# A change to a kernel

A Trainium2 kernel in raw Bass. Each change is traced through the code before it is run; then its result is given, and at the end why.

## The inputs

From the reference program:

~~~python
D_MODEL = 1024
BATCH = 1
SEQ = 512
DEPTH = 1
DEC_BATCH = 8
DEC_SEQ = 4
PAST_LEN = 4096
PAGE_SIZE = 128
CHUNK = 128
D_A = D_MODEL
H_A = 4
DH_A = D_A // H_A
D_RNN = D_MODEL
H_B = 8
BLK_B = D_RNN // H_B
CONV_W = 4
LRU_C = 8.0
N_GROUPS = 4
E_PER_GROUP = 8
N_EXPERTS = N_GROUPS * E_PER_GROUP
D_EXPERT = 256
TOP_K_INNER = 2
EPS = 1e-6
D_IN = 2 * D_A + D_RNN + 2 * D_MODEL
SPLITS = (D_A, 2 * D_A, 2 * D_A + D_RNN, 2 * D_A + D_RNN + D_MODEL)
kernel_name = 'hybrid_gmlp_rglru_hmoe_step'
_drawn_inputs = setup_inputs
def setup_inputs(seed: int = 0) -> dict:
    key = jax.random.key(seed)
    ks = jax.random.split(key, 32)
    f32 = jnp.float32
    nrm = lambda k, shape, scale: jax.random.normal(k, shape, f32) * scale
    a_c = jax.random.uniform(ks[10], (DEPTH, D_RNN), f32, 0.9, 0.999)
    a0 = a_c ** (1.0 / LRU_C)
    return {
        'x_prompt': nrm(ks[0], (BATCH, SEQ, D_MODEL), 1.0),
        'x_sample': nrm(ks[1], (DEC_BATCH, DEC_SEQ, D_MODEL), 1.0),
        'state_lru_h': nrm(ks[2], (DEPTH, DEC_BATCH, D_RNN), 0.5),
        'state_conv': nrm(ks[3], (DEPTH, DEC_BATCH, CONV_W - 1, D_RNN), 1.0),
        'norm1': 1.0 + nrm(ks[4], (DEPTH, D_MODEL), 0.05),
        'w_in': nrm(ks[5], (DEPTH, D_MODEL, D_IN), D_MODEL ** -0.5),
        'ln_g': 1.0 + nrm(ks[6], (DEPTH, D_A), 0.05),
        'ln_b': nrm(ks[7], (DEPTH, D_A), 0.05),
        'w_s': nrm(ks[8], (DEPTH, H_A, CHUNK, CHUNK), CHUNK ** -0.5),
        'b_s': 1.0 + nrm(ks[9], (DEPTH, H_A, CHUNK), 0.1),
        'conv_w': nrm(ks[11], (DEPTH, CONV_W, D_RNN), CONV_W ** -0.5),
        'conv_b': nrm(ks[12], (DEPTH, D_RNN), 0.02),
        'lru_lambda': jnp.log(a0) - jnp.log1p(-a0),
        'w_rg_a': nrm(ks[13], (DEPTH, H_B, BLK_B, BLK_B), BLK_B ** -0.5),
        'b_rg_a': nrm(ks[14], (DEPTH, H_B, BLK_B), 0.02),
        'w_rg_x': nrm(ks[15], (DEPTH, H_B, BLK_B, BLK_B), BLK_B ** -0.5),
        'b_rg_x': nrm(ks[16], (DEPTH, H_B, BLK_B), 0.02),
        'w_out': nrm(ks[17], (DEPTH, D_MODEL, D_MODEL), D_MODEL ** -0.5),
        'norm2': 1.0 + nrm(ks[18], (DEPTH, D_MODEL), 0.05),
        'w_route_group': nrm(ks[19], (DEPTH, D_MODEL, N_GROUPS), D_MODEL ** -0.5),
        'b_route_group': nrm(ks[20], (DEPTH, N_GROUPS), 0.01),
        'w_route_expert': nrm(ks[21], (DEPTH, D_MODEL, N_EXPERTS), D_MODEL ** -0.5),
        'b_route_expert': nrm(ks[22], (DEPTH, N_EXPERTS), 0.01),
        'w_gate': nrm(ks[23], (DEPTH, N_EXPERTS, D_MODEL, D_EXPERT), D_MODEL ** -0.5),
        'w_up': nrm(ks[24], (DEPTH, N_EXPERTS, D_MODEL, D_EXPERT), D_MODEL ** -0.5),
        'w_down': nrm(ks[25], (DEPTH, N_EXPERTS, D_EXPERT, D_MODEL), D_EXPERT ** -0.5),
        'norm_f': 1.0 + nrm(ks[26], (D_MODEL,), 0.05),
    }
def setup_inputs(seed=0):
    import zlib
    import numpy as np
    out = dict(_drawn_inputs(seed))
    spreads = {}
    factors = {'b_rg_a': 5.34, 'b_rg_x': 5.368, 'b_route_group': 8.0, 'b_route_expert': 3.867}
    for name, (base, spread) in spreads.items():
        noise = np.random.default_rng([zlib.crc32(name.encode()), seed]).standard_normal(out[name].shape)
        drawn = base * np.exp(spread * noise) if base else spread * noise
        out[name] = __import__('jax').numpy.asarray(drawn.astype(out[name].dtype))
    for name, factor in factors.items():
        out[name] = (out[name] * factor).astype(out[name].dtype)
    return out
~~~

## The kernel

This version passes the check below. Parts that the changes do not touch are left out, as marked.

~~~python
from contextlib import ExitStack
import concourse.bass as bass
from concourse import mybir
P = 128
D = 1024
KT = D // P
SEQ = 512
NT = SEQ // P
DB, DS = 8, 4
S = DB * DS
TA = SEQ + S
TILES = NT + 1
HEADS = 4
TAPS = 4
NG, EG = 4, 8
NE = NG * EG
NL = NG + NE
FE = 256
CAP = 64
PAIRS = NE // 2
MAXCHUNK = -(-TA // CAP)
EXTRA = 2 * TA // CAP
HEAD = 12
TAIL = PAIRS - HEAD
XC_ = EXTRA + TAIL
EPS = 1e-6
UNITS_V, UNITS_J, UNITS_O = 8, 32, 8
O_FIRST = UNITS_V + UNITS_J
STEPS = O_FIRST + 2 * UNITS_O
POS = (0, 1, 3, 4, 2)
ORDER_A = ((0, 0), (0, 1), (0, 2), (1, 0), (0, 3), (1, 1), (1, 2), (1, 3))
EARLY = range(O_FIRST + 2, O_FIRST + 5)
TILE_AT = (0, 1, 4, 2, 3)
GROUP_A, GROUP_B = (0, 3), (3, 5)
RAW = 4
OUTC = 36
LENGTHS = (0, 1, 2, 3, NT)
READ = (1, 0, 2, NT - 1)
(C_G1, C_W0, C_CB, C_LAM, C_BA, C_BX, C_H0, C_ST, C_G2, C_LG, C_LB) = (0, 1, 5, 6, 7, 8, 9, 17, 41, 42, 43)
NCH = 44
NOWHERE = 4096.0
ODD = 1024.0
MASKED = 1e30
FIRST = 1
# ... lines 45 to 49 left out
ALU = mybir.AluOpType
ACT = mybir.ActivationFunctionType
AX = mybir.AxisListType.X
GELU_K = 0.7978845608028654
GELU_C = 0.044715
class Steps:
    def __init__(self, eng, sem):
        self.eng, self.sem, self.base, self.n = eng, sem, 0, 0
    def then(self, ins):
        self.n += 1
        ins.then_inc(self.sem, 1)
        self.eng.wait_ge(self.sem, self.base + self.n)
    def mark(self, ins):
        self.n += 1
        ins.then_inc(self.sem, 1)
        return self.base + self.n
    def upto(self, count):
        self.eng.wait_ge(self.sem, count)
    def enter(self, i, per, first=0):
        self.start, self.per = self.base + self.n - first * per, per
        self.base, self.n = self.start + i * per, 0
    def leave(self, times):
        assert self.n == self.per, (self.n, self.per)
        self.base, self.n = self.start + times * self.per, 0
def build(nc, x, wmix, wgate, chan, wst, bs, rows, wr, br, wmoe, y, vp, vs, st):
    xnd = nc.dram_tensor("xnd", (TA, D), F32, kind="Internal").ap()
    ytok = nc.dram_tensor("ytok", (2 * TA, D), F32, kind="Internal").ap()
    def at(name, offset, shape, dt=F32):
        return nc.alloc_sbuf_tensor_at(name, shape, dt, offset=BASE + offset)
    K = 1024
    BASE = -(-nc.sbuf_base // 64) * 64
    GU = KT * 512
    EW = GU + 2 * D
# ... lines 83 to 87 left out
    R_V = 162 * K
# ... lines 89 to 91 left out
    XRW = 3 + SEQ + DB * 7
    (XC, A, TR, TI, M, U, U1, GA) = [at(n, R_V + i * tw, [P, TA]) for i, n in
                                     enumerate(("xc", "a", "tr", "ti", "m", "u", "u1", "ga"))]
    XR = at("xr", R_V + 8 * tw, [P, XRW])
    R_M = 98 * K
# ... lines 97 to 105 left out
    R_W = 130 * K
# ... lines 107 to 111 left out
    R_T = R_W + 8 * K
# ... lines 113 to 122 left out
    R_E = R_W + 16 * K
# ... lines 124 to 130 left out
    def small(name, shape, dt=F32):
        size = 4
        for n in shape[1:]:
            size *= n
        t = at(name, top[0], shape, dt)
        top[0] += -(-size // 32) * 32
        return t
    ch = small("ch", [P, KT, NCH])
    ident = small("ident", [P, P])
# ... lines 140 to 158 left out
    xn2T = at("xn2T", late, [P, KT, 2 * P])
# ... lines 160 to 167 left out
    tok_at = at("tok_at", late, [P, TA])
    wlast = at("wlast", late + 2176, [P, TA])
    wtmp = at("wtmp", late + 4352, [P, TA])
    slot_at = at("slot_at", late + 6528, [P, 2])
    dgt = at("dgt", late + 6784, [P, 2, P])
    stk = at("stk", late + 7808, [3 * S, S])
    ms = small("ms", [P, KT, S])
    sp = small("sp", [P, 512])
    xsT = small("xsT", [P, KT, S])
    so = small("so", [P, KT, OUTC])
    wrt = small("wrt", [P, KT, NL])
    brt = small("brt", [P, NL])
    ss = small("ss", [P, TILES])
    rstd = small("rstd", [P, TILES])
    ssa = small("ssa", [P, TILES])
    lg = small("lg", [P, TILES, NL])
    r4 = small("r4", [P, TILES, NG])
    oh = small("oh", [P, TILES, NG])
    r1 = small("r1", [P, 8, TILES])
    key = small("key", [P, TILES, NE])
    ohe = small("ohe", [P, 2, TILES, NE])
    mcnt = small("mcnt", [P, TILES, NE], BF16)
    cum = small("cum", [P, TILES + 1, NE], BF16)
    onesb = small("onesb", [P, P], BF16)
    upperb = small("upperb", [P, P], BF16)
# ... lines 193 to 217 left out
    WH, WL = (wh[:, 0, :], wh[:, 1, :], wh2[:]), (wl[:, 0, :], wl[:, 1, :], wl2[:])
    assert BASE + top[0] <= nc.sbuf_usable_end, top[0] / K
    with ExitStack() as ctx:
        ps = ctx.enter_context(nc.psum_tensor("ps", [P, 8, 512], F32))
        def sem(name):
            return ctx.enter_context(nc.semaphore(name))
# ... lines 224 to 283 left out
        merged = sem("merged")
        x1_ready = sem("x1_ready")
        n2_ms = sem("n2_ms")
        n2_sq = sem("n2_sq")
        n2_rt = sem("n2_rt")
        xn2_ready = sem("xn2_ready")
        xn2T_mm = sem("xn2T_mm")
        xT2_sb = [sem("xT2_act"), sem("xT2_dve")]
        rows_mm = sem("rows_mm")
        last_tile = sem("last_tile")
        xT2_mm = sem("xT2_mm")
        lg_mm = sem("lg_mm")
        ex_in = sem("ex_in")
        ex_out = sem("ex_out")
        cnt_in = sem("cnt_in")
        rank_mm = sem("rank_mm")
        pos_ready = sem("pos_ready")
        tab_mm = sem("tab_mm")
        tab_ready = sem("tab_ready")
        rsk_ready = sem("rsk_ready")
        rt_mm = sem("rt_mm")
        rt_ready = sem("rt_ready")
        total_mm = sem("total_mm")
        posx_ready = sem("posx_ready")
        tabx_mm = sem("tabx_mm")
# ... lines 309 to 337 left out
        block = ctx.enter_context(nc.Block())
        def rowsof(t):
            return S if t == NT else P
        xp_tiles = [x[t * P:t * P + rowsof(t), :] for t in range(TILES)]
        y_tiles = [y[t * P:t * P + rowsof(t), :] for t in range(TILES)]
        NCONST = 16 * 8
        def v_banks(half):
            return ([0, 1, 2, 3], 4, 6) if half == 0 else ([5, 7, 0, 1], 2, 3)
        O_BANKS = ((0, 1), (2, 5))
        O_ROWS = (6, 7)
        def unit_at(n):
            half, u = ORDER_A[n - O_FIRST] if n < O_FIRST + UNITS_O else divmod(n - O_FIRST - UNITS_O, 4)
            return O_FIRST + ORDER_A.index((half, u))
        TB = (5, 7, 4, 6, 5, 7, 4, 6)
        PARTS = ((0, GU // 2), (GU // 2, GU), (GU, EW))
        LAST_GU = ((GU // 2, 3 * GU // 4), (3 * GU // 4, GU))
        LAST_DOWN = ((GU, GU + D), (GU + D, EW))
        ZB = (4, 5, 2, 3)
        LAST_BANK = (4, 2, 6)
        SAMPLE_BANK = 2
        PE_TILE, PE_BANK = NT - 1, 0
        LGB, TABB, TOTB, WARMB = (3, 3, 3, 3, 1), 0, 5, 2
        RKB = {GROUP_A: 7, GROUP_B: 2}
        def split_at(n):
            return (n - O_FIRST) % 3
        def row(t, m):
            return t.rearrange("p (a n) -> p a n", a=1).broadcast_to([P, m, t.shape[1]])
        def lg_at(p):
            return ps[0:rowsof(TILE_AT[p]), LGB[p], p * NL:(p + 1) * NL]
        @block.sync
        def _(sp_):
            e = sp_
            def tile_in(t):
                e.dma_start(xt[0:rowsof(t), t, :], xp_tiles[t]).then_inc(x_in[t], 16)
            def unit_in(n):
                e.dma_start(raw[:, n, :, :], wmix[n]).then_inc(raw_in[n], 16)
# ... lines 374 to 385 left out
            e.dma_start(bsh[:], bs.broadcast_to([P, HEADS * P]).rearrange("p (h t) -> p h t", h=HEADS)).then_inc(const_in, 16)
            e.dma_start(wrt[:], wr).then_inc(const_in, 16)
            e.dma_start(brt[:], br.broadcast_to([P, NL])).then_inc(const_in, 16)
            e.wait_ge(masks, 1)
            for b in range(DB):
# ... lines 391 to 396 left out
            def expert(q, s, n):
                for part in range(3):
                    expert_part(q, s, n, part)
            def expert_part(q, s, n, part):
                lo, hi = PARTS[part]
                e.dma_start(wslot[q][s][:, lo:hi], wmoe[n][:, lo:hi]).then_inc(part_in[part][q][s], 16)
            def next_units(j):
                for p in range(4):
                    e.wait_ge(lo_ready, j * 4 + (8 + p + 1))
                    e.sem_inc(held, 1)
                    e.wait_ge(sproj, j + 1)
                    e.sem_inc(held, 1)
                    e.dma_start(raw[:, p, :, :], wmix[bass.ds(j * 4 + (12 + p), 1)].rearrange("a p k c -> (a p) k c")).then_inc(raw_in[p], 16)
# ... lines 410 to 416 left out
            def step_in(n):
                e.wait_ge(lo_ready, n - 3)
                if n < O_FIRST + UNITS_O + RAW:
                    e.wait_ge(rows_mm, UNITS_V // 2 + (1, 1, 2, 3, 2, 3, 4, 4)[n - O_FIRST - RAW])
                e.dma_start(raw[:, n % RAW, :, :], wmix[unit_at(n)]).then_inc(raw_in[n % RAW], 16)
            def residual_in(p):
                t = TILE_AT[p]
                e.dma_start(x1[0:rowsof(t), t, :], xp_tiles[t]).then_inc(xres_in[p >= GROUP_B[0]], 16)
            def row_out(p, count):
                t = TILE_AT[p]
                e.wait_ge(x1_ready, count)
                e.dma_start(xnd[t * P:t * P + rowsof(t), :], x1[0:rowsof(t), t, :]).then_inc(xn_stored, 16)
            step_in(44)
            step_in(45)
# ... lines 431 to 454 left out
            expert_part(2, 1, 5, 0)
            def refill(q, count, number):
                for part, used in enumerate((gu_half, gu_mm, pair_mm)):
                    lo, hi = PARTS[part]
                    e.wait_ge(used, count)
                    e.sem_inc(held, 1)
                    for s in range(2):
                        e.dma_start(wslot[q][s][:, lo:hi], wmoe[bass.ds(number + s, 1), :, lo:hi].rearrange(
                            "a p c -> (a p) c")).then_inc(part_in[part][q][s], 16)
# ... lines 464 to 467 left out
            nx = e.value_load(nxi[0:1, 0:1], min_val=0, max_val=EXTRA)
            def further(count, m):
                ex = e.value_load(nxi[0:1, bass.ds(m + 1, 1)], min_val=0, max_val=NE - 1)
                for part, used in enumerate((gu_half, gu_mm, pair_mm)):
                    lo, hi = PARTS[part]
                    e.wait_ge(used, count)
                    e.sem_inc(held, 1)
                    e.dma_start(wslot[0][0][:, lo:hi], wmoe[bass.ds(ex, 1), :, lo:hi].rearrange(
                        "a p c -> (a p) c")).then_inc(part_in[part][0][0], 16)
# ... lines 477 to 483 left out
            refill(0, nx + HEAD, 2 * HEAD + 4)
            def last_half(lo, hi, signals):
                for s in range(2):
                    e.dma_start(wslot[1][s][:, lo:hi], wmoe[NE - 2 + s][:, lo:hi]).then_inc(signals[s], 16)
            e.wait_ge(gu_half, nx + (HEAD + 1))
            e.sem_inc(held, 1)
# ... lines 490 to 517 left out
        def _(g):
# ... lines 519 to 552 left out
            def gather_at(offsets):
                g.indirect_dma_start(
                    out=xg[:, :], out_offset=None, in_=xnd,
                    in_offset=bass.IndirectOffsetOnAxis(ap=offsets, axis=0),
                    bounds_check=TA - 1, oob_is_err=False).then_inc(xg_in, 16)
            def gather(table, column, count):
                g.tensor_copy(colg[:], table[:, 0, column]).then_inc(colg_copied, 1)
                g.wait_ge(colg_copied, count)
                g.sem_inc(held, 1)
                gather_at(colg[:, 0:1])
            def scatter_at(offsets):
                g.indirect_dma_start(
                    out=ytok, out_offset=bass.IndirectOffsetOnAxis(ap=offsets, axis=0),
                    in_=yo[:, :], in_offset=None, bounds_check=2 * TA - 1, oob_is_err=False).then_inc(y_out, 16)
            def scatter(table, column, count):
                g.wait_ge(yo_sb, FIRST + count)
                g.sem_inc(held, 1)
                g.tensor_copy(coly[:], table[:, 1, column]).then_inc(coly_copied, 1)
                g.wait_ge(coly_copied, count)
                g.sem_inc(held, 1)
                scatter_at(coly[:, 0:1])
# ... lines 574 to 601 left out
        def _(a):
            own = Steps(a, act_s)
            for first_one in (sproj_sb, xr_ev, u_ev, ga_ev, gates_ev, yo_sb, hT_sb):
                a.sem_inc(first_one, FIRST)
            def split_hi(n, slot, hslot, count):
                a.wait_ge(raw_in[slot], count)
                if n is not None and n >= 2:
                    a.wait_ge(unit_done, n - 1)
                a.activation(WH[hslot], raw[:, slot, :, :].rearrange("p k c -> p (k c)"),
                             ACT.Copy).then_inc(hi_ready, 1)
            a.wait_ge(ss_ready, 1)
            own.then(a.activation(rstd[:], ss[:], ACT.Sqrt))
            def x_hi(t):
                for b in range(2):
                    a.wait_ge(xT_ready, 2 * t + b + 1)
                    a.activation(xh[:, 4 * b:4 * b + 4, t * P:(t + 1) * P],
                                 ps[:, TB[2 * t + b], :].rearrange("p (k c) -> p k c", k=4), ACT.Copy).then_inc(xh_ready, 1)
            for t in range(TILES):
                r = rowsof(t)
# ... lines 621 to 632 left out
            for half in range(2):
                banks, sbank, fbank = v_banks(half)
                c = slice(half * 512, half * 512 + 512)
                for u in range(4):
                    n = half * 4 + u
                    a.wait_ge(unit_done, n + 1)
                    if n == UNITS_V - 1:
                        a.activation(sp[:], ps[:, sbank, :], ACT.Copy).then_inc(vsum, 1)
                    split_hi(n + 2, (n + 2) % RAW, n % 2, 16 * ((n + 2) // RAW + 1))
                    if n == 4:
                        a.wait_ge(vfold, 1)
                        a.activation(v[0:S, NT, 0:512], ps[0:S, v_banks(0)[2], :], ACT.Gelu_apprx_tanh).then_inc(v_gelu, 1)
                if half == 0:
                    a.activation(sp[:], ps[:, sbank, :], ACT.Copy).then_inc(vsum, 1)
                for t in range(NT):
                    a.activation(v[:, t, c], ps[:, banks[t], :], ACT.Gelu_apprx_tanh).then_inc(v_gelu, 1)
# ... lines 649 to 652 left out
            with a.Fori(0, KT) as j:
                smp = lambda t: t[:, SEQ:TA]
                def raw_count(extra):
                    return j * 16 + 16 * (2 + extra + 1)
                a.wait_ge(sproj, j + 1)
                a.wait_ge(sproj_T, FIRST + j)
                a.activation(sp[:], ps[:, 6, :], ACT.Copy).then_inc(sproj_sb, 1)
                a.wait_ge(unit_done, j * 4 + 9)
                split_hi(None, 2, 0, raw_count(0))
                a.wait_ge(conv_done, FIRST + j)
                a.activation(XR[:, 3:3 + SEQ], ps[:, 0, :], ACT.Copy).then_inc(xr_ev, 1)
                a.wait_ge(sproj_T, FIRST + j + 1)
                a.activation(sq[:].rearrange("p u s -> p (u s)"), ps[:, 7, 0:4 * S], ACT.Copy).then_inc(sq_sb, 1)
                a.wait_ge(sq_sb, j + 1)
                a.activation(XR[:, 3 + SEQ:XRW].rearrange("p (b s) -> p b s", b=DB)[:, :, 3:7],
                             sq[:, 0, :].rearrange("p (b s) -> p b s", b=DB), ACT.Copy).then_inc(xr_ev, 1)
                a.wait_ge(unit_done, j * 4 + 10)
                split_hi(None, 3, 1, raw_count(0))
                a.wait_ge(ya_done, FIRST + j)
                a.activation(U[:, 0:SEQ], ps[:, 1, :], ACT.Copy).then_inc(u_ev, 1)
                a.activation(smp(U), sq[:, 1, :], ACT.Copy).then_inc(u_ev, 1)
                a.wait_ge(u_ev, FIRST + j * 2 + 2)
                a.activation(U1[:], U[:], ACT.Square).then_inc(u_sq, 1)
# ... lines 676 to 697 left out
                a.wait_ge(m_poly, j + 1)
                a.activation(M[:], M[:], ACT.Sqrt).then_inc(m_sqrt, 1)
            def squares(h, p, count):
                t = TILE_AT[p]
                r = rowsof(t)
                a.wait_ge(x1_ready, count)
                a.wait_ge(n2_sq, count - 1)
                a.activation(junk2[0:r, 0:512], x1[0:r, t, h * 512:h * 512 + 512], ACT.Square,
                             accum_out=(ssa, ss)[h][0:r, p:p + 1]).then_inc(n2_sq, 1)
            def xT2_copy(count, k):
                a.wait_ge(xT2_mm, count)
                a.activation(xn2T[:, k:k + 2, :], ps[:, 6, :].rearrange("p (k c) -> p k c", k=2), ACT.Copy).then_inc(xT2_sb[0], 1)
            for m in range(2 * UNITS_O):
                n = O_FIRST + m
                a.wait_ge(unit_done, n)
                if m in (5, 8):
                    if m == 8:
                        a.wait_ge(vfold, 3)
                    a.activation(sp[:], ps[:, O_ROWS[m // 8], :], ACT.Copy).then_inc(vsum, 1)
                if n + 2 < STEPS:
                    split_hi(None, (n + 2) % RAW, split_at(n + 2), 16 * ((n + 2) // RAW + 1))
                if m == 5:
                    a.wait_ge(so_ready, 1)
                    squares(0, 0, 1)
                    squares(0, 1, 2)
                if m == 6:
                    squares(0, 2, 3)
                if m == 7:
# ... lines 726 to 733 left out
                    a.activation(rstd[:, 0:3], ss[:, 0:3], ACT.Sqrt).then_inc(n2_rt, 1)
                if m == 12:
                    squares(0, 3, 7)
                    squares(0, 4, 8)
                if m == 13:
                    xT2_copy(6, 0)
            squares(1, 3, 9)
            a.wait_ge(xT2_mm, 8)
            a.activation(xn2T[:, 4:KT, 0:P], ps[:, 6, :].rearrange("p (k c) -> p k c", k=4), ACT.Copy).then_inc(xT2_sb[0], 1)
            squares(1, 4, 10)
            a.wait_ge(n2_ms, 3)
            a.activation(rstd[:, 3:5], ss[:, 3:5], ACT.Sqrt).then_inc(n2_rt, 1)
            for cleared in (xg, yo):
                a.activation(cleared[:], x1[:, 0, :], ACT.Copy, scale=0.0).then_inc(zeroed, 1)
            a.wait_ge(ex_in, 2)
            a.activation(r4[:], r4[:], ACT.Exp).then_inc(ex_out, 1)
            a.wait_ge(ex_in, 3)
            a.activation(r1[:, 3, :], r1[:, 2, :], ACT.Exp).then_inc(ex_out, 1)
            def expert_pass(G, scale):
                a.activation(warm[:], ones[:, 0:1], ACT.Silu)
                a.wait_ge(gu_mm, G + 1)
                a.activation(hs[:], ps[:, 2, 0:FE], ACT.Silu, scale=scale).then_inc(silu_done, 1)
                a.wait_ge(hT_mm, G + 1)
                a.activation(hT[:].rearrange("p f c -> p (f c)"), ps[:, 3, 0:2 * P], ACT.Copy).then_inc(hT_sb, 1)
                a.wait_ge(pair_mm, G + 1)
                a.wait_ge(y_out, G * 16 + 16)
                a.activation(yo[:], ps[:, 6:8, :].rearrange("p b c -> p (b c)"), ACT.Copy).then_inc(yo_sb, 1)
            a.wait_ge(rt_ready, 1)
            expert_pass(0, rt[:, 0:1])
# ... lines 763 to 771 left out
            for n, t in enumerate(LENGTHS):
# ... lines 773 to 782 left out
                a.wait_ge(n2_sq, 2 * TILES + n)
                a.activation(junk3[0:r, :], rows_, ACT.Square, accum_out=ss[0:r, t:t + 1]).then_inc(n2_sq, 1)
                a.wait_ge(n2_sq, 2 * TILES + n + 1)
                a.activation(rstd[0:r, t:t + 1], ss[0:r, t:t + 1], ACT.Sqrt, scale=1.0 / D, bias=eps[0:r, :]).then_inc(fin_sq, 1)
        @block.vector
        def _(d):
            own = Steps(d, dve_s)
            for first_one in (conv_done, ya_done, merged, xgT_sb, hm_ready):
                d.sem_inc(first_one, FIRST)
            def split_lo(hslot, slot, count):
                d.wait_ge(hi_ready, count)
                d.tensor_tensor(WL[hslot], raw[:, slot, :, :].rearrange("p k c -> p (k c)"),
                                WH[hslot].bitcast(F32), ALU.subtract).then_inc(lo_ready, 1)
            d.memset(ss[:], float(D)).then_inc(ss_ready, 1)
            def x_lo(t):
                for b in range(2):
                    d.wait_ge(xh_ready, 2 * t + b + 1)
                    part = slice(4 * b, 4 * b + 4), slice(t * P, t * P + P)
                    d.tensor_tensor(xl[:, part[0], part[1]], ps[:, TB[2 * t + b], :].rearrange("p (k c) -> p k c", k=4),
                                    xh[:, part[0], part[1]].bitcast(F32), ALU.subtract).then_inc(xl_ready, 1)
# ... lines 803 to 844 left out
            def bc(t, n):
                return t.rearrange("p (t a) -> p t a", a=1).broadcast_to([P, t.shape[1], n])
            def router_constants():
# ... lines 848 to 853 left out
                for w in range(0, 4, 2):
                    d.tensor_scalar(place[:, :, :, w], block, float(8 * w), None, ALU.add)
                    own.then(d.tensor_scalar(turn[:], block[:, :, 0], 2.0, float(8 * w + 15), ALU.mult, ALU.add))
                    own.then(d.scalar_tensor_tensor(out=place[:, :, :, w + 1], in0=block, scalar=-1.0,
                                                    in1=bc(turn[:], 8), op0=ALU.mult, op1=ALU.add))
                own.then(d.tensor_scalar(slots[:, CAP:P], slots[:, CAP:P], ODD - CAP, None, ALU.add))
                own.then(d.reduce_sum(r1[:, 7, 0:1], upper[:], axis=AX))
                for y_ in range(2):
                    for s in range(2):
                        for p in range(TILES):
                            d.tensor_scalar(tokv[:, y_, s, p:p + 1], r1[:, 7, 0:1], 1.0,
                                            NOWHERE - (P - 1) - TILE_AT[p] * P - y_ * s * TA, ALU.mult, ALU.add)
                own.then(d.memset(mcnt[:], 0.0))
                d.tensor_copy(onesb[:], ones[:])
                own.then(d.tensor_copy(upperb[:], upper[:]))
                tv = tokv[:].rearrange("p y s t -> p (y s t)")
                hi_ = tokc[:, 0].rearrange("p y s t -> p (y s t)")
                own.then(d.tensor_copy(hi_, tv))
                own.then(d.tensor_tensor(tokc[:, 1].rearrange("p y s t -> p (y s t)"), tv, hi_, ALU.subtract))
                own.then(d.tensor_tensor(wrt[:], wrt[:], ch[:, :, C_G2:C_G2 + 1].broadcast_to([P, KT, NL]), ALU.mult))
                d.memset(eps[:], EPS)
                d.memset(ssa[:], float(D) / 2).then_inc(so_ready, 1)
            own.then(d.memset(bnag[:], 1.0))
            for n in range(UNITS_V):
                split_lo(n % 2, (n + 2) % RAW, n + 3)
# ... lines 879 to 901 left out
            def early_lo(n):
                split_lo(split_at(n), n % RAW, n + 1)
# ... lines 904 to 998 left out
            channel(KT - 1, True)
            def add_rows(half, p, bank):
                t = TILE_AT[p]
                c = slice(half * 512, half * 512 + 512)
                r = rowsof(t)
                d.scalar_tensor_tensor(out=x1[0:r, t, c], in0=ps[0:r, bank, :], scalar=0.5, in1=x1[0:r, t, c],
                                       op0=ALU.mult, op1=ALU.add).then_inc(x1_ready, 1)
            def xT2_copy(count, bank, k):
                d.wait_ge(xT2_mm, count)
                d.tensor_copy(xn2T[:, k:k + 2, :], ps[:, bank, :].rearrange("p (k c) -> p k c", k=2)).then_inc(xT2_sb[1], 1)
            def bc2(t, n):
                return t.rearrange("p s (t a) -> p s t a", a=1).broadcast_to([P, t.shape[1], t.shape[2], n])
            def first_max(out, keys, a, b, maxv, n, compare):
                own.then(d.reduce_max(maxv, keys, axis=AX))
                for p in range(a, b):
                    i = d.scalar_tensor_tensor(out=out[:, p - a, :], in0=keys[:, p - a, :], scalar=maxv[:, p - a:p - a + 1],
                                               in1=first[:, 0:n], op0=ALU.is_ge, op1=ALU.mult)
                    (own.then if p == b - 1 else own.mark)(i)
                own.then(d.reduce_max(r1[:, 1, a:b], out, axis=AX))
                own.then(d.tensor_tensor(out, out, bc(r1[:, 1, a:b], n), compare))
            def route_groups(a, b):
                for p in range(a, b):
                    r = rowsof(TILE_AT[p])
                    i = d.scalar_tensor_tensor(out=lg[0:r, p, :], in0=lg_at(p), scalar=rstd[0:r, p:p + 1], in1=brt[0:r, :],
                                               op0=ALU.mult, op1=ALU.add)
                    (own.then if p == b - 1 else own.mark)(i)
                first_max(oh[:, a:b, :], lg[:, a:b, 0:NG], a, b, r1[:, 0, a:b], NG, ALU.not_equal)
                d.tensor_tensor(r4[:, a:b, :], lg[:, a:b, 0:NG], bc(r1[:, 0, a:b], NG), ALU.subtract).then_inc(ex_in, 1)
                own.then(d.scalar_tensor_tensor(
                    out=lg[:, a:b, NG:NL].rearrange("p t (g e) -> p t g e", e=EG),
                    in0=oh[:, a:b, :].rearrange("p t (g o) -> p t g o", o=1).broadcast_to([P, b - a, NG, EG]), scalar=-MASKED,
                    in1=lg[:, a:b, NG:NL].rearrange("p t (g e) -> p t g e", e=EG), op0=ALU.mult, op1=ALU.add))
            def route_first(a, b):
                first_max(ohe[:, 0, a:b, :], lg[:, a:b, NG:NL], a, b, r1[:, 4, a:b], NE, ALU.is_equal)
                own.then(d.scalar_tensor_tensor(out=key[:, a:b, :], in0=ohe[:, 0, a:b, :], scalar=-2 * MASKED, in1=lg[:, a:b, NG:NL],
                                                op0=ALU.mult, op1=ALU.add))
            def route_second(a, b):
                first_max(ohe[:, 1, a:b, :], key[:, a:b, :], a, b, r1[:, 5, a:b], NE, ALU.is_equal)
# ... lines 1037 to 1050 left out
            def route_columns(a, b):
                pairs = ohe[:, :, a:b, :].rearrange("p s t (e h) -> p s t e h", h=2)
                own.then(d.tensor_tensor(colh[:, :, a:b, :], pairs[:, :, :, :, 0], pairs[:, :, :, :, 1], ALU.add))
                for part in range(2):
                    for y_ in range(2):
                        d.tensor_tensor(toks[:, part, :, a:b, y_, :], colh[:, :, a:b, :],
                                        bc2(tokc[:, part, y_, :, a:b], PAIRS), ALU.mult).then_inc(pos_ready, 1)
            def rstd_parts(a, b):
                own.then(d.tensor_copy(rsp[:, 0, a:b], rstd[:, a:b]))
                own.then(d.tensor_tensor(rsr[:, a:b], rstd[:, a:b], rsp[:, 0, a:b], ALU.subtract))
                own.then(d.tensor_copy(rsp[:, 1, a:b], rsr[:, a:b]))
                own.then(d.tensor_tensor(rsp[:, 2, a:b], rsr[:, a:b], rsp[:, 1, a:b], ALU.subtract))
            def rstd_columns(a, b):
                for part in range(3):
                    d.tensor_tensor(rsk[:, part, :, a:b, :], colh[:, :, a:b, :],
                                    rsp[:, part, a:b].rearrange("p (s t c) -> p s t c", s=1, c=1).broadcast_to([P, 2, b - a, PAIRS]),
                                    ALU.mult).then_inc(rsk_ready, 1)
            def route_ranks(a, b):
                n = b - a
                own.then(d.tensor_tensor(pick[:, :, a:b, :].rearrange("p s t e -> p s (t e)"),
                                         ohe[:, :, a:b, :].rearrange("p s t e -> p s (t e)"),
                                         row(ps[:, RKB[a, b], a * NE:b * NE], 2), ALU.mult))
                own.then(d.reduce_sum(rk[:, :, a:b], pick[:, :, a:b, :], axis=AX))
            def route_slots(a, b, s):
                d.tensor_tensor(posh[:, s, a:b, :], row(slots[:], b - a), bc(rk[:, s, a:b], P), ALU.is_equal).then_inc(pos_ready, 1)
# ... lines 1076 to 1170 left out
            def extra_counts():
                d.wait_ge(total_mm, 1)
                own.then(d.tensor_tensor(c8[:], bc(ps[:, TOTB, 0:NE], nck), row(caps[:], NE), ALU.is_gt))
                own.then(d.reduce_sum(xcnt[:, 0, :], c8[:], axis=AX))
                own.then(d.tensor_tensor_scan(xcnt[:, 1, :], ones[:, 0:NE], xcnt[:, 0, :], 0.0, ALU.mult, ALU.add))
                own.then(d.tensor_tensor(xcnt[:, 2, :], xcnt[:, 1, :], xcnt[:, 0, :], ALU.subtract))
                own.then(d.tensor_copy(nxi[0:1, 0:1], xcnt[0:1, 1, NE - 1:NE]))
                own.then(d.tensor_tensor(key17[0:1], xcnt[0:1, 1:2, :].broadcast_to([1, EXTRA, NE]),
                                         iota[0:1, 0:EXTRA].rearrange("p (m a) -> p m a", a=1).broadcast_to([1, EXTRA, NE]), ALU.is_le))
                own.then(d.reduce_sum(cnt17[0:1, :], key17[0:1], axis=AX))
                d.tensor_copy(nxi[0:1, 1:1 + EXTRA], cnt17[0:1, :]).then_inc(nx_ready, 1)
# ... lines 1182 to 1207 left out
            def rows_bank(b):
                k = slice(b * 4, b * 4 + 4)
                return d.tensor_tensor(xgT[:, k, :], ps[:, b, :].rearrange("p (k c) -> p k c", c=P),
                                       ch[:, k, C_G2:C_G2 + 1].broadcast_to([P, 4, P]), ALU.mult)
            def rows_T(G):
                d.wait_ge(xgT_half, G + 1)
                rows_bank(0).then_inc(rows_half, 1)
                d.wait_ge(xgT_mm, FIRST + G + 1)
                rows_bank(1).then_inc(xgT_sb, 1)
            def extra_columns():
                d.wait_ge(tabx_mm, 1)
                own.then(d.tensor_copy(rtx[:, 0:EXTRA], ps[:, 4, 2 * EXTRA:3 * EXTRA]))
                own.then(d.tensor_scalar(idxx[:, :, 0:EXTRA], ps[:, 4, 0:2 * EXTRA].rearrange("p (y c) -> p y c", y=2), -1.0, NOWHERE,
                                         ALU.mult, ALU.add))
                d.wait_ge(nx_ready, 1)
                nx = d.value_load(nxi[0:1, 0:1], min_val=0, max_val=EXTRA)
                d.tensor_copy(idxx[:, :, bass.ds(nx, TAIL)], idx[:, :, HEAD:PAIRS]).then_inc(extra_ready, 1)
                d.tensor_copy(rtx[:, bass.ds(nx, TAIL)], rt[:, HEAD:PAIRS]).then_inc(extra_ready, 1)
                d.wait_ge(extra_ready, 2)
                return nx
            def gated(G, scale):
                d.wait_ge(silu_done, G + 1)
                d.scalar_tensor_tensor(out=hm[:], in0=ps[:, 2, FE:2 * FE], scalar=scale, in1=hs[:],
                                       op0=ALU.mult, op1=ALU.mult).then_inc(hm_ready, 1)
# ... lines 1232 to 1265 left out
            def last_sums(t):
                return ps[:, LAST_BANK[t]:LAST_BANK[t] + 2, :].rearrange("p b c -> p (b c)")
            def slot(s, t, rows_):
                d.wait_ge(back_in[t][s], 16)
                return d.scalar_tensor_tensor(out=x1[:, t, :], in0=gy[:, s, t, :], scalar=gate[:, s, POS[t]:POS[t] + 1],
                                              in1=rows_, op0=ALU.mult, op1=ALU.add)
            def combine(t):
                own.then(slot(0, t, x1[:, t, :]))
                own.then(slot(1, t, x1[:, t, :]))
            def add_last(t, count):
                d.wait_ge(last_mm, count)
                d.tensor_tensor(x1[:, t, :], last_sums(t), x1[:, t, :], ALU.add).then_inc(added[t], 1)
            def final(t, rows_):
                r = rowsof(t)
                d.wait_ge(fin_sq, LENGTHS.index(t) + 1)
                own.then(d.reciprocal(rstd[0:r, t:t + 1], rstd[0:r, t:t + 1]))
                d.scalar_tensor_tensor(out=yf[0:r, t, :], in0=rows_, scalar=rstd[0:r, t:t + 1], in1=nf[0:r, :],
                                       op0=ALU.mult, op1=ALU.mult).then_inc(fin_ready, 1)
# ... lines 1284 to 1297 left out
        def _(pe):
            for first_one in (sproj_T, gates_mm, xgT_mm):
                pe.sem_inc(first_one, FIRST)
            def keep_warm(n, bank, of):
                for _ in range(n):
                    pe.matmul(ps[:, bank, :], of[:], row(of[:], 4), start=True, stop=True)
            def product(out, sh, sl, mh_, ml_, start, stop):
                pe.matmul(out, sh, mh_, start=start, stop=False)
                pe.matmul(out, sl, mh_, start=False, stop=False)
                return pe.matmul(out, sh, ml_, start=False, stop=stop)
            def sample_rows(slots_, u, sbank, sts):
                for q in range(4):
                    k = 2 * u - 2 + q
                    from_ = raw[:, slots_[q // 2], :, :].rearrange("p k c -> p (k c)")
                    i = pe.matmul(ps[S * q:S * q + S, sbank, :], sts[:, k, :], from_[:, q % 2 * 512:q % 2 * 512 + 512],
                                  start=k < 4, stop=k >= 4, tile_position=(0, S * q), skip_group_check=True)
                i.then_inc(rows_mm, 1)
            def v_rows(half, before, after_unit):
                banks, sbank, fbank = v_banks(half)
                for u in range(4):
# ... lines 1318 to 1332 left out
                    after_unit(u)
            def fold_rows(bank, count):
                pe.wait_ge(vsum, count)
                pe.matmul(ps[0:S, bank, :], fold[:], sp[:], start=True, stop=True).then_inc(vfold, 1)
            def nothing(*_):
                pass
# ... lines 1339 to 1352 left out
            def v_before0(u, t):
                if u == 0 and t < NT:
                    xT(t + 1)
                    pe.wait_ge(xl_ready, 2 * t + 2)
                    if t == NT - 1:
                        pe.wait_ge(xs_ready, 1)
                if u == 0 and t == NT:
                    pe.wait_ge(xl_ready, 2 * NT)
                    pe.wait_ge(masks, 6)
                    pe.matmul(ps[:, 7, :], ones[:], wsT[:].rearrange("p h t -> p (h t)"), start=True, stop=True).then_inc(rs_mm, 1)
# ... lines 1363 to 1366 left out
            def v_before(u, t):
                if u == 0 and t == 1:
                    pe.wait_ge(bt_ready, KT)
                if u == 0 and t == 2:
                    pe.wait_ge(v_gelu, 1)
                if u == 0 and t == 3:
                    pe.wait_ge(v_gelu, 2)
                if u == 0 and t == NT:
                    pe.wait_ge(v_gelu, 3)
            def v_after(u):
                if u == 0:
                    fold_rows(v_banks(0)[2], 1)
# ... lines 1379 to 1458 left out
            def a_before(half, u):
                pe.wait_ge(merged, FIRST + 2 * u + 2)
                if half == 0:
                    if u == 0:
                        pe.wait_ge(xr_ev, FIRST + KT * 2)
                        pe.wait_ge(u_ev, FIRST + KT * 2)
                    if u == 1:
                        pe.wait_ge(sproj_sb, FIRST + KT)
                elif u == 0:
                    pe.wait_ge(ga_ev, FIRST + KT * 2)
                    pe.wait_ge(gates_ev, FIRST + KT * 4)
            def b_before(half, u):
                if u == 0:
                    pe.wait_ge(x1_ready, (2, 5)[half])
            def x1T(bank, where):
                for i, (t, k) in enumerate(where):
                    l = pe.transpose(ps[:, bank, i * P:(i + 1) * P], x1[:, t, k * P:(k + 1) * P], ident[:])
                l.then_inc(xT2_mm, 1)
            def logits(p, i, ks):
                for k in ks:
                    l = pe.matmul(lg_at(p), xn2T[:, k, i * P:(i + 1) * P], wrt[:, k, :], start=k == 0, stop=k == KT - 1,
                                  skip_group_check=True)
                return l
            def rank_terms(bank, a, b, moving, stationary, start, stop):
                return pe.matmul(ps[:, bank, a * NE:b * NE], stationary[:], moving, start=start, stop=stop, skip_group_check=True)
            def both(tiles, ks):
                return [(t, k) for k in ks for t in tiles]
            for m in range(UNITS_O):
                o_unit(O_FIRST + m, 0, *ORDER_A[m], a_before)
                if m == 5:
                    fold_rows(4, 3)
                if m == 6:
                    pe.wait_ge(x1_ready, 2)
                    x1T(6, both((0, 1), (0, 1)))
                    pe.wait_ge(x1_ready, 3)
                    x1T(4, both((0, 1), (2, 3)))
            for m in range(UNITS_O, 2 * UNITS_O):
# ... lines 1496 to 1498 left out
                    pe.wait_ge(xT2_sb[0], 1)
                    x1T(6, both((0, 1), (4, 5)))
                    pe.wait_ge(xT2_sb[1], 1)
                    fold_rows(4, 4)
                    x1T(7, both((0, 1), (6, 7)))
                if m == 9:
                    pe.wait_ge(x1_ready, 6)
                    for k in range(KT):
                        l = pe.transpose(ps[:, 4, k * S:(k + 1) * S], x1[0:S, NT, k * P:(k + 1) * P], ident[0:S, 0:S])
                    l.then_inc(xT2_mm, 1)
                    pe.wait_ge(xT2_sb[0], 2)
                    pe.wait_ge(xT2_sb[1], 2)
                    logits(0, 0, range(KT))
                    logits(1, 1, range(KT))
                if m == 10:
                    pe.wait_ge(xT2_sb[1], 3)
                    for k in range(KT):
                        l = pe.matmul(lg_at(2), xsT[:, k, :], wrt[:, k, :], start=k == 0, stop=k == KT - 1,
                                      skip_group_check=True)
                    l.then_inc(lg_mm, 1)
                if m == 12:
                    pe.wait_ge(x1_ready, 8)
                    x1T(6, both((2, 3), (0, 1)))
                    x1T(4, both((2, 3), (2, 3)))
                if m == 14:
                    pe.wait_ge(xT2_sb[0], 3)
                    pe.wait_ge(xT2_sb[1], 4)
                    logits(3, 0, range(4))
                    logits(4, 1, range(4))
            pe.wait_ge(x1_ready, 9)
            x1T(6, [(2, k) for k in range(4, KT)])
            pe.wait_ge(cnt_in, 1)
            rank_terms(RKB[GROUP_A], *GROUP_A, cum[:, 0:3, :].rearrange("p t e -> p (t e)"), onesb, True, False)
            rank_terms(RKB[GROUP_A], *GROUP_A, mcnt[:, 0:3, :].rearrange("p t e -> p (t e)"), upperb, False, True).then_inc(rank_mm, 1)
            pe.wait_ge(x1_ready, 10)
            x1T(4, [(3, k) for k in range(4, KT)])
            pe.wait_ge(xT2_sb[0], 4)
            logits(3, 0, range(4, KT))
            pe.wait_ge(xT2_sb[1], 5)
            logits(4, 1, range(4, KT)).then_inc(lg_mm, 1)
            rank_terms(RKB[GROUP_B], *GROUP_B, cum[:, 3:4, :].broadcast_to([P, 2, NE]), onesb, True, False)
            keep_warm(4, TOTB, ones)
            pe.wait_ge(cnt_in, 2)
            rank_terms(RKB[GROUP_B], 4, 5, mcnt[:, 3, :], onesb, False, False)
            rank_terms(RKB[GROUP_B], *GROUP_B, mcnt[:, 3:5, :].rearrange("p t e -> p (t e)"), upperb, False, True).then_inc(rank_mm, 1)
            def table(a, b, s, start, stop):
                for p in range(a, b):
                    r = rowsof(TILE_AT[p])
                    for part in range(2):
                        l = pe.matmul(ps[:, TABB, 0:2 * PAIRS], posh[0:r, s, p, :],
                                      toks[0:r, part, s, p].rearrange("p y c -> p (y c)"),
                                      start=start and p == a and part == 0, stop=stop and p == b - 1 and part == 1,
                                      skip_group_check=True)
                return l
# ... lines 1553 to 1558 left out
            pe.wait_ge(pos_ready, 12)
            table(*GROUP_B, 1, False, True).then_inc(tab_mm, 1)
            keep_warm(1, TOTB, ones)
            pe.wait_ge(rsk_ready, 6)
# ... lines 1563 to 1587 left out
            def transposes(G):
                pe.wait_ge(xg_in, G * 16 + 16)
                pe.wait_ge(xgT_sb, FIRST + G)
                for c in range(KT):
                    l = pe.transpose(ps[:, c // 4, (c % 4) * P:(c % 4 + 1) * P], xg[:, c * P:(c + 1) * P], ident[:])
                    if c == 3:
                        l.then_inc(xgT_half, 1)
                l.then_inc(xgT_mm, 1)
            def tile_half(h, stationary, rows_, start, stop):
                return pe.matmul(ps[:, PE_BANK + h, :], stationary, rows_, start=start, stop=stop)
            def tile_terms(stationary, rows_, stop):
                for h in range(2):
                    l = tile_half(h, stationary, rows_[:, h * 512:h * 512 + 512], False, stop)
                return l
            def sample_terms(stationary, rows_, start, stop):
                for h in range(2):
                    l = pe.matmul(ps[0:S, SAMPLE_BANK + h, :], stationary, rows_[:, h * 512:h * 512 + 512], start=start, stop=stop)
                return l
            def last_terms(t, stationary, rows_, start, stop):
                for h in range(2):
                    l = pe.matmul(ps[:, LAST_BANK[t] + h, :], stationary, rows_[:, h * 512:h * 512 + 512], start=start, stop=stop)
                return l
# ... lines 1610 to 1680 left out
            def last_rows(t):
                last_terms(t, wlast[:, t * P:(t + 1) * P], yo, t != 0, True).then_inc(last_mm, 1)
# ... lines 1683 to 1697 left out
_INS = ["x", "wmix", "wgate", "chan", "wst", "bs", "rows", "wr", "br", "wmoe"]
_OUTS = [("y", (TA, D)), ("vp", (P, D)), ("vs", (S, D)), ("st", (P, KT, OUTC))]
# ... lines 1700 to 1704 left out
    def token_units(w):
        return w.reshape(4, 2, P, 2, 512).transpose(3, 0, 2, 1, 4).reshape(8, P, KT, P)
# ... lines 1707 to 1725 left out
def kernel(**inputs):
# ... lines 1727 to 1732 left out
    for name in _INS:
        a = _np.ascontiguousarray(laid[name])
        arrays[f"in_{name}"] = a
        args.append(nc.dram_tensor(f"in_{name}", a.shape, mybir.dt.from_np(a.dtype), kind="ExternalInput").ap())
    for name, shape in _OUTS:
        args.append(nc.dram_tensor(f"out_{name}", shape, F32, kind="ExternalOutput").ap())
# ... lines 1739 to 1746 left out
~~~

## The check

Each version is built for the chip and then run in the instruction-level simulator with its race detector on. The run must end, and the outputs must be finite and agree with the reference within bounds. A version can fail by a data race, a semaphore race, a deadlock, NaN or inf, wrong values, a read of memory that it has not written, or a refusal by the build. The simulator fills memory that was never written with NaN and refuses most reads of bytes that still belong to an earlier tile.

## Change 1, to the kernel above

~~~diff
--- before.py
+++ after.py
@@ -177,6 +177,7 @@
     so = small("so", [P, KT, OUTC])
     wrt = small("wrt", [P, KT, NL])
     brt = small("brt", [P, NL])
+    halves2 = small("halves2", [P, NL])
     ss = small("ss", [P, TILES])
     rstd = small("rstd", [P, TILES])
     ssa = small("ssa", [P, TILES])
@@ -293,6 +294,8 @@
         last_tile = sem("last_tile")
         xT2_mm = sem("xT2_mm")
         lg_mm = sem("lg_mm")
+        lgT_mm = sem("lgT_mm")
+        lgT_sb = sem("lgT_sb")
         ex_in = sem("ex_in")
         ex_out = sem("ex_out")
         cnt_in = sem("cnt_in")
@@ -358,6 +361,7 @@
         PE_TILE, PE_BANK = NT - 1, 0
         LGB, TABB, TOTB, WARMB = (3, 3, 3, 3, 1), 0, 5, 2
         RKB = {GROUP_A: 7, GROUP_B: 2}
+        LT_BANK, LT = 3, 160
         def split_at(n):
             return (n - O_FIRST) % 3
         def row(t, m):
@@ -707,9 +711,16 @@
             def xT2_copy(count, k):
                 a.wait_ge(xT2_mm, count)
                 a.activation(xn2T[:, k:k + 2, :], ps[:, 6, :].rearrange("p (k c) -> p k c", k=2), ACT.Copy).then_inc(xT2_sb[0], 1)
+            def by_tokens(count, lo, hi):
+                a.wait_ge(lgT_mm, count)
+                a.activation(sp[:, lo:hi], ps[:, LT_BANK, LT + lo:LT + hi], ACT.Copy).then_inc(lgT_sb, 1)
             for m in range(2 * UNITS_O):
                 n = O_FIRST + m
                 a.wait_ge(unit_done, n)
+                if m == 10:
+                    by_tokens(1, 0, 2 * P)
+                if m == 11:
+                    by_tokens(2, 2 * P, 2 * P + S)
                 if m in (5, 8):
                     if m == 8:
                         a.wait_ge(vfold, 3)
@@ -743,6 +754,7 @@
             squares(1, 4, 10)
             a.wait_ge(n2_ms, 3)
             a.activation(rstd[:, 3:5], ss[:, 3:5], ACT.Sqrt).then_inc(n2_rt, 1)
+            by_tokens(3, 0, 2 * P)
             for cleared in (xg, yo):
                 a.activation(cleared[:], x1[:, 0, :], ACT.Copy, scale=0.0).then_inc(zeroed, 1)
             a.wait_ge(ex_in, 2)
@@ -863,6 +875,7 @@
                         for p in range(TILES):
                             d.tensor_scalar(tokv[:, y_, s, p:p + 1], r1[:, 7, 0:1], 1.0,
                                             NOWHERE - (P - 1) - TILE_AT[p] * P - y_ * s * TA, ALU.mult, ALU.add)
+                d.tensor_tensor(halves2[:], ident[:, 0:NL], ident[:, CAP:CAP + NL], ALU.add)
                 own.then(d.memset(mcnt[:], 0.0))
                 d.tensor_copy(onesb[:], ones[:])
                 own.then(d.tensor_copy(upperb[:], upper[:]))
@@ -1474,11 +1487,14 @@
                 for i, (t, k) in enumerate(where):
                     l = pe.transpose(ps[:, bank, i * P:(i + 1) * P], x1[:, t, k * P:(k + 1) * P], ident[:])
                 l.then_inc(xT2_mm, 1)
-            def logits(p, i, ks):
+            def logits_T(rows_, lo, hi, ks):
                 for k in ks:
-                    l = pe.matmul(lg_at(p), xn2T[:, k, i * P:(i + 1) * P], wrt[:, k, :], start=k == 0, stop=k == KT - 1,
-                                  skip_group_check=True)
+                    h = CAP * (k % 2)
+                    l = pe.matmul(ps[h:h + NL, LT_BANK, LT + lo:LT + hi], wrt[:, k, :], rows_[:, k, :], start=k < 2, stop=k >= KT - 2,
+                                  tile_position=(0, h), skip_group_check=True)
                 return l
+            def logits(p, lo):
+                return pe.matmul(lg_at(p), sp[:, lo:lo + rowsof(TILE_AT[p])], halves2[:], start=True, stop=True, skip_group_check=True)
             def rank_terms(bank, a, b, moving, stationary, start, stop):
                 return pe.matmul(ps[:, bank, a * NE:b * NE], stationary[:], moving, start=start, stop=stop, skip_group_check=True)
             def both(tiles, ks):
@@ -1508,14 +1524,15 @@
                     l.then_inc(xT2_mm, 1)
                     pe.wait_ge(xT2_sb[0], 2)
                     pe.wait_ge(xT2_sb[1], 2)
-                    logits(0, 0, range(KT))
-                    logits(1, 1, range(KT))
+                    logits_T(xn2T, 0, 2 * P, range(KT)).then_inc(lgT_mm, 1)
                 if m == 10:
                     pe.wait_ge(xT2_sb[1], 3)
-                    for k in range(KT):
-                        l = pe.matmul(lg_at(2), xsT[:, k, :], wrt[:, k, :], start=k == 0, stop=k == KT - 1,
-                                      skip_group_check=True)
-                    l.then_inc(lg_mm, 1)
+                    logits_T(xsT, 2 * P, 2 * P + S, range(KT)).then_inc(lgT_mm, 1)
+                    pe.wait_ge(lgT_sb, 1)
+                    logits(0, 0)
+                    logits(1, P)
+                    pe.wait_ge(lgT_sb, 2)
+                    logits(2, 2 * P).then_inc(lg_mm, 1)
                 if m == 12:
                     pe.wait_ge(x1_ready, 8)
                     x1T(6, both((2, 3), (0, 1)))
@@ -1523,8 +1540,7 @@
                 if m == 14:
                     pe.wait_ge(xT2_sb[0], 3)
                     pe.wait_ge(xT2_sb[1], 4)
-                    logits(3, 0, range(4))
-                    logits(4, 1, range(4))
+                    logits_T(xn2T, 0, 2 * P, range(4))
             pe.wait_ge(x1_ready, 9)
             x1T(6, [(2, k) for k in range(4, KT)])
             pe.wait_ge(cnt_in, 1)
@@ -1533,10 +1549,13 @@
             pe.wait_ge(x1_ready, 10)
             x1T(4, [(3, k) for k in range(4, KT)])
             pe.wait_ge(xT2_sb[0], 4)
-            logits(3, 0, range(4, KT))
+            logits_T(xn2T[:, :, 0:P], 0, P, range(4, KT))
             pe.wait_ge(xT2_sb[1], 5)
-            logits(4, 1, range(4, KT)).then_inc(lg_mm, 1)
+            logits_T(xn2T[:, :, P:2 * P], P, 2 * P, range(4, KT)).then_inc(lgT_mm, 1)
             rank_terms(RKB[GROUP_B], *GROUP_B, cum[:, 3:4, :].broadcast_to([P, 2, NE]), onesb, True, False)
+            pe.wait_ge(lgT_sb, 3)
+            logits(3, 0)
+            logits(4, P).then_inc(lg_mm, 1)
             keep_warm(4, TOTB, ones)
             pe.wait_ge(cnt_in, 2)
             rank_terms(RKB[GROUP_B], 4, 5, mcnt[:, 3, :], onesb, False, False)
~~~

### Trace

1. The hunks, in order.
- New SBUF tensor `halves2` [P, NL] = [128, 36] fp32.
- New semaphores `lgT_mm`, `lgT_sb`.
- `LT_BANK, LT = 3, 160`: a scratch region in PSUM bank 3 from column 160.
- ScalarE: `by_tokens` waits on `lgT_mm`, copies `ps[:, 3, 160+lo:160+hi]` into `sp[:, lo:hi]`, increments `lgT_sb`; called at m == 10 and m == 11, directly after `a.wait_ge(unit_done, n)`.
- ScalarE: `by_tokens(3, 0, 256)` after the second rstd Sqrt.
- VectorE: `halves2 = ident[:, 0:36] + ident[:, 64:100]`.
- TensorE: `logits_T` writes transposed logits to partitions h..h+35 (h = 0 or 64) of bank 3; the new `logits` folds `sp` with `halves2` into `lg_at(p)`.
- TensorE m == 9: `logits_T` over columns 160..415, increments `lgT_mm`.
- TensorE m == 10: `logits_T` for the sample rows, waits `lgT_sb` 1 and 2, three folds.
- TensorE m == 14 and tail: group B by the same route, wait `lgT_sb >= 3`.

2. Shapes and space. `halves2` adds 144 bytes rounded to 160; the total cannot be formed from the printed lines. In `logits_T`, the stationary operand `wrt[:, k, :]` is [128, 36], the moving operand `xn2T[:, k, :]` is [128, 256], and the output is [36, 256] starting at partition 0 or 64 with `tile_position=(0, h)`. The Trainium skill, "TensorE: Matmul & The Clock Gate", states that the column tile position must equal the output's start partition at 0/32/64/96; both values match. Columns run 160..415 and, for `xsT`, 416..447, inside 512. The fold takes `sp[:, lo:lo+r]` [128, r] against [128, 36], giving [r, 36], the shape of `lg_at(p)`. The build has legal operands here.

3. Column overlap in bank 3. `LGB = (3, 3, 3, 3, 1)`, so `lg_at(0..3)` cover columns 0..143 of bank 3 and `lg_at(4)` sits in bank 1. 144 <= 160, so data bytes are disjoint.

4. Arithmetic and flags. `halves2[q, j]` is 1 at q = j and q = 64 + j, so the fold adds the even-k and odd-k partial sums. `start=k < 2` opens each half once; h = 0 touches quadrants 0-1, h = 64 quadrants 2-3, so the two groups clear different bits. In group B, k = 0..3 run at m == 14 and k = 4..7 continue with start false on column halves 160..287 and 288..415; no printed start-true matmul hits bank 3 in between. Partitions 36..63 and 100..127 are copied too and meet weight zero; bank 3 is a full v bank in `v_banks(0)`, so they hold written finite values as far as printed lines show.

5. Does TensorE's new wait inside m == 10 have a producer that can run? The meaning of `unit_done` comes from ScalarE's first loop: `a.wait_ge(unit_done, n + 1)` for unit n precedes `split_hi(n + 2, ..., n % 2, ...)`, which overwrites the hi slot unit n used. So count n + 1 means unit n is finished, and count n means unit n − 1 is finished. In the output loop n = 40 + m. At m == 10 ScalarE waits `unit_done >= 50` (unit m = 9 finished), then `by_tokens(1, ...)` waits `lgT_mm >= 1`. At m == 11 it waits `unit_done >= 51` (unit m = 10 finished), then `by_tokens(2, ...)`.

6. Where TensorE stands. The body of `o_unit` and lines 1496 to 1498 are left out. The printed first loop has `o_unit(O_FIRST + m, ...)` at the head of the trip with the `if m == ...` blocks after it, and the three omitted lines open the second loop's trip ahead of all printed `if` blocks. The printed lines of the trip contain no other unit call, so unit m is issued before the block for m. TensorE order: unit 9, block 9 (`lgT_mm` → 1), unit 10, block 10 (`lgT_mm` → 2, wait `lgT_sb` 1, wait `lgT_sb` 2).

7. Cycle test for `lgT_sb >= 2`. It needs ScalarE past `unit_done >= 51`, supplied by unit 10, already issued before block 10. Unit 10 (n = 50) needs the hi split made at ScalarE trip m = 8 (`n + 2 = 50`), which precedes any `by_tokens`. Unit 11 needs the split of trip m = 9, also earlier. ScalarE trip m = 10 needs `lgT_mm >= 1` from block 9, whose waits on `xT2_sb[0] >= 2` are unchanged and served before ScalarE trip 10 only if the omitted lines 726 to 733 place that copy at m <= 9; the passing order with the Sqrt in that range is consistent. Trip 10's `split_hi` waits on `raw_in` for n = 52, released by `lo_ready >= 49`, independent of block 10. No cycle appears. The tail is equally free: `by_tokens(3)` follows `squares(1, 4, 10)` and `n2_ms >= 3`, neither depending on `lg_mm` 2 in printed lines, while `lgT_mm` 3 depends on the `xT2_sb[0]` copy issued earlier on ScalarE.

8. Bank 3, first copy against TensorE. `by_tokens(1, 0, 256)` reads `ps[:, 3, 160:416]` on all 128 partitions once `unit_done >= 50` and `lgT_mm >= 1`. TensorE, after block 9, runs unit 10 and then
`pe.wait_ge(xT2_sb[1], 3)`
`logits_T(xsT, 2 * P, 2 * P + S, range(KT))`,
writing bank 3, columns 416..447, all four quadrants. The wait `pe.wait_ge(lgT_sb, 1)` comes after these eight matmuls. Is there an indirect order? `xT2_sb[1]` is VectorE's counter, fed by the transposes of block 9; unit 10's hi slot came from ScalarE trip 8. Nothing printed puts ScalarE's copy before that write. The Trainium skill, "PSUM — Partial Sum Buffer", states that two engines on one bank and quadrant collide even at disjoint columns. This pair is unordered.

9. Bank 3, second copy. After `lgT_sb >= 1`, TensorE issues `logits(0, 0)` and `logits(1, P)`, writing bank 3 columns 0..71 on 128 partitions. ScalarE meanwhile needs only `unit_done >= 51` and `lgT_mm >= 2`, both met by then, to read `ps[:, 3, 416:448]`. `pe.wait_ge(lgT_sb, 2)` stands after the two folds, so a second same-bank pair overlaps with no semaphore between them.

10. Remaining places. `sp` is overwritten by `by_tokens(1)` after `lgT_mm >= 1`, which comes from a matmul later than `fold_rows(4, 4)`; matmuls complete in program order, so that read is finished. `by_tokens(3)` likewise follows the folds of block 10. `halves2` is written without its own increment, but `own.then(d.memset(mcnt...))` follows at once and `so_ready` later. At m == 14, `logits_T` writes bank 3, from which VectorE's `route_groups(0, 3)` reads `lg_at(0..2)`; its call site is left out. The tail folds follow `lgT_sb >= 3`, which orders them after the last copy.

11. Weighing. No build refusal, no deadlock and no value error follows from the printed lines. The first fault is in block 10: ScalarE's reads of bank 3 and TensorE's writes to the same bank have no ordering semaphore on any schedule (steps 8 and 9), though the bytes are disjoint. If the detector judged by bytes alone, the version could pass. The forecast is a PSUM bank conflict reported as a data race.

Verdict before the run: it fails with a data race (chance of passing: 30 in 100).

### Result

The version failed with a data race.

~~~text
PsumBankConflict: PSUM bank conflict (core 0): Activation READ(ps) and the earlier PE WRITE(ps) both use PSUM bank 3, partitions 0-31, and nothing orders them: the earlier instruction is PE instruction #1383 and engine Activation is only synchronized with PE instructions through #1381.
Prior Instruction I-3364 :  PE Matmult out=[dt.float32@ps_set+1572:[[4096, 128], [1, 36]]] in=[dt.float32@halves2_138_set:[[36, 128], [1, 36]], dt.float32@sp_133_set+128:[[512, 128], [1, 128]]] start_tensor_calc=True stop_tensor_calc=True tile_size=(128, 128) tile_position=(0, 0) 
Current Instruction I-1208 : ACT Activation wait:S[lgT_mm]>=2 out=[dt.float32@sp_133_set+256:[[512, 128], [1, 32]]] in=[dt.float32@ps_set+1952:[[4096, 128], [1, 32]], 0, 1, 0] func=ActivationFunctionType.Copy  update:S[lgT_sb]++1
~~~

## Trying a fix

Step 9 found this pair: PE #1383 is `logits(1, P)`, writing bank 3 from column 36, and Activation reads columns 416 to 447 after `lgT_mm` 2, synchronized only through #1381. Both folds need `lgT_sb` 2 first; step 8's `logits_T(xsT, ...)` likewise needs `lgT_sb` 1.

~~~diff
--- before.py
+++ after.py
@@ -1528,9 +1528,9 @@
                 if m == 10:
                     pe.wait_ge(xT2_sb[1], 3)
+                    pe.wait_ge(lgT_sb, 1)
                     logits_T(xsT, 2 * P, 2 * P + S, range(KT)).then_inc(lgT_mm, 1)
-                    pe.wait_ge(lgT_sb, 1)
+                    pe.wait_ge(lgT_sb, 2)
                     logits(0, 0)
                     logits(1, P)
-                    pe.wait_ge(lgT_sb, 2)
                     logits(2, 2 * P).then_inc(lg_mm, 1)
                 if m == 12:
~~~

Block 10 now alternates: first copy, sample product, second copy, three folds, so neither copy can meet a TensorE write to bank 3. Both waits look free of a cycle: `lgT_mm` 1 comes from block 9, and unit 10 is likely issued before block 10. Counts stay the same. The remaining risk is bank 3 at m == 14 against the left-out call of `route_groups`, where the wait on `xT2_sb[1]` likely still orders it as before. Chance of passing: 80 in 100.

The patched version passed the check.

The pass confirms that bank 3 is free of the reported conflict and that the two moved waits close no cycle. It does not show that `pe.wait_ge(lgT_sb, 1)` had to move, since neither move was tested alone; the cause's "likewise needs" rests on step 8 only, and the first run reported nothing for that pair. The patch cures the fault and gives up the overlap of the second copy with the first two folds; it was not run on a chip.

## Why change 1 failed

The rule that decides the case is in the Trainium skill, "PSUM — Partial Sum Buffer": two engines on one bank and quadrant collide even at disjoint columns. Before the change, the printed ScalarE lines read nothing from bank 3 in this block. `lg_mm` was raised by the last of the three tiles' logits, after all of their writes to that bank.

By that page, a chip on which the accesses overlap raises `PSUM_COLLISION`, status 1004, and the reader mostly gets wrong data (not run).

The trace in hindsight. Step 9 decided it and holds. Step 8's "This pair is unordered" rested on the left-out VectorE lines behind `xT2_sb[1] >= 3`; both accesses of that pair had run before I-3364 and drew no report, so the first run speaks against that claim and its repetition in step 11: some order through the left-out lines is likely. The patched version orders the pair explicitly, so its pass does not settle the point either. Steps 6 and 7 rested on left-out lines; both runs agree with the order that they assumed, and the patched version ran to its end. The first result settles the doubt in step 11: for two engines' accesses to PSUM the detector judges by bank and partitions, not by bytes. Step 10's suspicion at m == 14 was not reached in the first run; the patched version leaves those lines alone and passed.

To carry over. When a change places a scratch region in spare columns of a PSUM bank already in use, list for each ScalarE or VectorE access every matmul into that bank, on a 32-partition quadrant of the access, issued after the one the access waits on. Unless something else orders them, a wait for that access must stand ahead of those matmuls, whatever columns they write.
